# A change to a kernel

A Trainium2 kernel in raw Bass. Each change is traced through the code before it is run; then its result is given, and at the end why.

## The inputs

From the reference program:

~~~python
D_MODEL = 1024
BATCH = 1
SEQ = 512
DEPTH = 1
DEC_BATCH = 1
DEC_SEQ = 64
PAST_LEN = 512
CHUNK = 64
Q_BLOCK = 128
EPS = 1e-6
R_HEADS = 4
R_DK = 128
R_DV = 2 * R_DK
ROPE_BASE = 10000.0
D_HEADS = 4
D_DH = 128
D_DV = 2 * D_DH
R_QK_W = R_HEADS * R_DK
R_V_W = R_HEADS * R_DV
D_QK_W = D_HEADS * 2 * D_DH
D_V_W = D_HEADS * D_DV
SPLITS = (R_QK_W, R_QK_W, R_V_W, R_V_W, D_QK_W, D_QK_W, D_V_W, D_MODEL, D_MODEL)
SPLIT_POINTS = tuple(int(s) for s in np.cumsum(SPLITS)[:-1])
IN_W = int(sum(SPLITS))
N_GROUPS = 4
EXP_PER_GROUP = 4
N_EXPERTS = N_GROUPS * EXP_PER_GROUP
TOP_K = 2
D_FF = 512
kernel_name = "hybrid_retention_diffattn_hmoe_stream_step"
F32 = jnp.float32
_drawn_inputs = setup_inputs
def setup_inputs(seed: int = 0) -> dict:
    key = jax.random.key(seed)
    ks = jax.random.split(key, 32)
    nrm = lambda k, shape, scale: jax.random.normal(k, shape, F32) * scale
    gain = lambda k, shape: 1.0 + 0.02 * jax.random.normal(k, shape, F32)
    L = DEPTH
    return {
        "x_prompt": nrm(ks[0], (BATCH, SEQ, D_MODEL), 1.0),
        "x_sample": nrm(ks[1], (DEC_BATCH, DEC_SEQ, D_MODEL), 1.0),
        "cache_k": nrm(ks[2], (L, DEC_BATCH, PAST_LEN, D_HEADS, 2 * D_DH), 1.0),
        "cache_v": nrm(ks[3], (L, DEC_BATCH, PAST_LEN, D_HEADS, D_DV), 1.0),
        "state_ret": nrm(ks[4], (L, DEC_BATCH, R_HEADS, R_DK, R_DV), 1.0),
        "g_mix": gain(ks[5], (L, D_MODEL)),
        "w_in": nrm(ks[6], (L, D_MODEL, IN_W), D_MODEL ** -0.5),
        "g_q": gain(ks[7], (L, D_DH)),
        "g_k": gain(ks[8], (L, D_DH)),
        "lambda_q1": nrm(ks[9], (L, D_DH), 0.1),
        "lambda_k1": nrm(ks[10], (L, D_DH), 0.1),
        "lambda_q2": nrm(ks[11], (L, D_DH), 0.1),
        "lambda_k2": nrm(ks[12], (L, D_DH), 0.1),
        "g_ret": gain(ks[13], (L, R_DV)),
        "w_ret_o": nrm(ks[14], (L, R_V_W, D_MODEL), R_V_W ** -0.5),
        "g_sub": gain(ks[15], (L, D_DV)),
        "w_diff_o": nrm(ks[16], (L, D_V_W, D_MODEL), D_V_W ** -0.5),
        "w_out": nrm(ks[17], (L, D_MODEL, D_MODEL), D_MODEL ** -0.5),
        "g_ffn": gain(ks[18], (L, D_MODEL)),
        "w_group": nrm(ks[19], (L, D_MODEL, N_GROUPS), D_MODEL ** -0.5),
        "b_group": nrm(ks[20], (L, N_GROUPS), 0.01),
        "w_expert": nrm(ks[21], (L, D_MODEL, N_EXPERTS), D_MODEL ** -0.5),
        "b_expert": nrm(ks[22], (L, N_EXPERTS), 0.01),
        "w_gate": nrm(ks[23], (L, N_EXPERTS, D_MODEL, D_FF), D_MODEL ** -0.5),
        "w_up": nrm(ks[24], (L, N_EXPERTS, D_MODEL, D_FF), D_MODEL ** -0.5),
        "w_down": nrm(ks[25], (L, N_EXPERTS, D_FF, D_MODEL), D_FF ** -0.5),
    }
def setup_inputs(seed=0):
    import zlib
    import numpy as np
    out = dict(_drawn_inputs(seed))
    spreads = {}
    factors = {'g_k': 2.703,
     'g_ret': 2.899,
     'g_sub': 7.526,
     'b_group': 18.273,
     'b_expert': 16.227,
     'g_ffn': 3.097}
    for name, (base, spread) in spreads.items():
        noise = np.random.default_rng([zlib.crc32(name.encode()), seed]).standard_normal(out[name].shape)
        drawn = base * np.exp(spread * noise) if base else spread * noise
        out[name] = __import__('jax').numpy.asarray(drawn.astype(out[name].dtype))
    for name, factor in factors.items():
        out[name] = (out[name] * factor).astype(out[name].dtype)
    return out
~~~

## The kernel

This version passes the check below. Parts that the changes do not touch are left out, as marked.

~~~python
import math
import numpy as np
import concourse.bass as bass
from concourse import mybir
P = 128
D_MODEL = 1024
PROMPT = 512
SAMPLE = 64
PAST = 512
CHUNK = 64
TT = 5
PT = PROMPT // P
ROWS = TT * P
REAL = PROMPT + SAMPLE
EPS = 1e-6
H = 4
DK = 128
DV = 256
IN_W = 8192
KC = D_MODEL // P
COLS = 512
# ... lines 22 to 30 left out
BLK = 2048
# ... lines 32 to 37 left out
BPC = D_MODEL * COLS // P // BLK
# ... lines 39 to 45 left out
BLOCK = 32
STRIPS = P // BLOCK
# ... lines 48 to 53 left out
SECTION = [("k", 4096, 0), ("k", 4608, 512), ("q", 3072, 0), ("q", 3584, 512), ("rq", 0, 0), ("rk", 512, 0),
# ... lines 55 to 88 left out
        self.eng, self.sem, self.n, self.base = eng, sem, 0, 0
# ... lines 90 to 93 left out
def build(nc, a, o):
# ... lines 95 to 98 left out
    def at(name, shape, dt, offset):
        size = (2 if dt == mybir.dt.bfloat16 else 4) * int(np.prod(shape[1:]))
        end[0] = offset + (size + 31) // 32 * 32
        assert end[0] <= nc.sbuf_top, (name, end[0])
        return nc.alloc_sbuf_tensor_at(name, shape, dt, offset=offset)
# ... lines 104 to 110 left out
    s_hi = after("s_hi", [P, KC, ROWS], f32r)
    s_lo = after("s_lo", [P, KC, PROMPT], f32r)
# ... lines 113 to 135 left out
    X = end[0]
# ... lines 137 to 139 left out
    x_tok = at("x_tok", [P, TT, D_MODEL], f32, X + 30720)
# ... lines 141 to 147 left out
    od = at("od", [P, TT, D_MODEL], f32, X + 10240)
# ... lines 149 to 163 left out
    decay = at("decay", [P, H, P], f32, X + 30720)
    inter = after("inter", [P, H, P], f32)
    wk = after("wk", [P, TT, H], f32)
# ... lines 167 to 179 left out
    ro = at("ro", [P, TT, D_MODEL], f32, X + 77312)
    gate_at = [X + 45056, X + 58880, X, X + 30720, X + 98304]
    gate = [at(f"gate{i}", [P, TT, COLS], f32, gate_at[i]) for i in range(5)]
# ... lines 183 to 188 stand in the diff
    top = after("top", [P, 3], f32)
    neg_top = after("neg_top", [P, 2], f32)
# ... lines 191 to 209 left out
    raw_x = [at(f"raw_x{i}", [P, BLK], f32, at_) for i, at_ in enumerate(extra_at)]
    lo_x = [at(f"lo_x{i}", [P, BLK], f32r, at_) for i, at_ in enumerate(extra_at)]
# ... lines 212 to 221 left out
    x_hi, x_lo = at("x_hi", [P, KC, P], f32r, X + 98304), after("x_lo", [P, KC, P], f32r)
    silu = after("silu", [P, D_FF], f32)
    act_t = at("act_t", [P, D_FF], f32, X + 67072)
    y_exp0, y_exp1 = at("y_exp0", [P, D_MODEL], f32, X + 53248), at("y_exp1", [P, D_MODEL], f32, S_AT + 32768)
    y_exp = (y_exp0, y_exp1)
    rows_a = at("rows_a", [P, D_MODEL], f32, X + 93696)
# ... lines 228 to 235 left out
    ps = nc.alloc_psum_tensor("ps", [P, 8, COLS], f32)
    psf = ps[:, :, :].rearrange("p b c -> p (b c)")
    def scratch(name, rows, cols):
        return nc.dram_tensor(name, (rows, cols), f32, kind="Internal").ap()
    zT = {"k": scratch("zT_k", D_MODEL, ROWS), "q": scratch("zT_q", D_MODEL, ROWS),
          "rq": scratch("zT_rq", COLS, ROWS), "rk": scratch("zT_rk", COLS, ROWS)}
    z = {"rk": scratch("z_rk", ROWS, COLS),
# ... lines 243 to 248 stand in the diff
        return ap[t0 * P:t1 * P, c0:c1].rearrange("(t p) c -> p t c", p=P)
    def sem(name):
        return nc.alloc_semaphore(name)
    raw_full = [sem(f"raw_full{s}") for s in range(RAW)]
    hi_ready, lo_ready, blocks_used = sem("hi_ready"), sem("lo_ready"), sem("blocks_used")
    gmix_in, ident_in, gen_in, x_scaled = sem("gmix_in"), sem("ident_in"), sem("gen_in"), sem("x_scaled")
    raw_early, hi_early, lo_early = [sem(f"raw_early{i}") for i in range(3)], sem("hi_early"), sem("lo_early")
# ... lines 256 to 262 stand in the diff
    fold_ready, folded = sem("fold_ready"), sem("folded")
    z_ready, z_evacuated, z_staged = sem("z_ready"), sem("z_evacuated"), sem("z_staged")
# ... lines 265 to 276 left out
    rv_in = [sem("rv_in0"), sem("rv_in1")]
    st_loaded = sem("st_loaded")
# ... lines 279 to 285 stand in the diff
    wrs_ready, x2_squared, x2_rooted = sem("wrs_ready"), sem("x2_squared"), sem("x2_rooted")
    y_init, slots_empty = sem("y_init"), sem("slots_empty")
# ... lines 288 to 298 left out
    def chunk_block(n):
        c, half = divmod(n, BPC)
        if c < IN_CHUNKS:
            w, c0 = a["w_in"][0], SECTION[c][1]
        else:
            p, j = divmod(c - IN_CHUNKS, 2)
            w, c0 = a[("w_diff_o", "w_ret_o", "w_out")[p]][0], j * COLS
        return w[half * 512:(half + 1) * 512, c0:c0 + COLS].rearrange("(k p) c -> p k c", p=P)
# ... lines 307 to 330 left out
    def dense_hi(act, n):
        act.wait_ge(raw_full[dense_raw(n)], 16 * (n // WR + 1 if n < LAST else 1))
        if n >= LAST:
            act.wait_ge(p_evacuated, TT * (3 + n - LAST))
        elif n >= WR:
            act.wait_ge(blocks_used, n - WR + 1)
        nc.scalar.copy(hi_slots[dense_hi_at(n)], raw_slots[dense_raw(n)]).then_inc(hi_ready, 1)
    def dense_lo(dve, n):
        dve.wait_ge(hi_ready, n + 1)
        nc.vector.tensor_tensor(lo_slots[dense_raw(n)], raw_slots[dense_raw(n)], hi_slots[dense_hi_at(n)].bitcast(f32),
                                ALU.subtract).then_inc(lo_ready, 1)
    def split_hi(act, j, i, q):
# ... lines 343 to 350 left out
        nc.scalar.copy(hi_of(i, q), raw_of(i, q)).then_inc(hi_ready, 1)
# ... lines 352 to 363 left out
    def split_lo(dve, j, i, q):
        dve.wait_ge(hi_ready, number(j, i, q) + 1)
        nc.vector.tensor_tensor(lo_of(i, q), raw_of(i, q), hi_of(i, q).bitcast(f32),
                                ALU.subtract).then_inc(lo_ready, 1)
    def wait_product(eng, ready, chunks_before, c, t):
        if t < TT - 1:
            eng.wait_ge(ready, (TT - 1) * (c - chunks_before) + t + 1)
        else:
            eng.wait_ge(blocks_used, BPC * (c + 1))
    def out_unit(x, t):
        return TT * x + t if x < 4 else 4 * TT + 2 * ORDER.index(t) + x - 4
    def wait_out(eng, x, t):
        if x < 4:
            wait_product(eng, p_ready, IN_CHUNKS, IN_CHUNKS + x, t)
        elif t != ORDER[-1]:
            eng.wait_ge(p_ready, 4 * (TT - 1) + 2 * ORDER.index(t) + x - 3)
        else:
            eng.wait_ge(blocks_used, BPC * (IN_CHUNKS + x + 1))
# ... lines 382 to 392 left out
    def values_split(h, t):
        return (TT + PT) * h + sum(len(V_TILES[k]) for k in range(t + 1))
    def value_parts(h, t, cached):
        if cached:
            return vc_tok[:, t, :], vc_hi[:, t, :], vc_lo[:, t, :]
        rows = slice(0, P if t < PT else SAMPLE)
# ... lines 399 to 403 left out
    def scores_view(g):
# ... lines 405 to 407 left out
        return psf[:, 2 * COLS:2 * COLS + 2 * (PAST + SAMPLE)].rearrange("p (m c) -> p m c", m=2)
    def z_bank(u):
        return u if u < 8 else u % 2
    def source_unit(s, t):
        return 2 * TT * (s - 1) + 2 * (ORDER.index(t) if s == 4 else t)
# ... lines 413 to 415 left out
    def first_count(i, early, whole):
        return (whole, 1 if i == 2 else 2) if i in (2, 4) else (early, (1, 2, None, 3)[i])
    def first_block(t, i):
        k0, k1 = FIRST_PARTS[i]
        return t[:, k0 // 4, k0 % 4 * COLS:((k1 - 1) % 4 + 1) * COLS]
    def source_column(s, t, half):
# ... lines 422 to 427 stand in the diff
    def _(sp):
        def dense_load(n):
            if n == LAST:
                sp.wait_ge(state_stored, 32 * H)
            elif n > LAST:
                sp.wait_ge(src_ready, 2 * TT)
            elif n >= WR:
                sp.wait_ge(blocks_used, n - WR + 1)
# ... lines 436 to 442 stand in the diff
            if i == 0:
                sp.dma_start(gmix_col[:, :], a["g_mix_col"]).then_inc(gmix_in, 16)
            if i >= 2:
                sp.dma_start(first_block(raw, i).rearrange("p (k c) -> p k c", k=k1 - k0),
                             chunk_block(k0 // 4)[:, k0 % 4:(k1 - 1) % 4 + 1, :]).then_inc(first_landed(i), 16)
        dense_load(2)
# ... lines 449 to 455 stand in the diff
            i = DVE_CHUNKS.index(c)
            kind, _, c0 = SECTION[c]
            sp.wait_ge(z_turned, i + 1)
            for q in range(STRIPS):
                columns = zT[kind][c0:c0 + COLS, :].rearrange("(j a) (t q b) -> q a t j b", a=BLOCK, q=STRIPS, b=BLOCK)
# ... lines 461 to 467 stand in the diff
            g = n - FILL_AT
            if 0 <= g < NG:
                e = EPG * g
                sp.dma_start(x_slots[e * CAP:(e + EPG) * CAP, :].rearrange("(e c) x -> c e x", e=EPG)[0:P, :, :],
                             a["c_empty"][g % 2].unsqueeze(1).to_broadcast([P, EPG, XW])).then_inc(slots_empty, 16)
            elif g == NG:
                both = a["c_empty"].rearrange("s p x -> (s p) x")
                sp.dma_start(x_slots[PAD:PAD + 2 * P, :], both).then_inc(slots_empty, 16)
                sp.dma_start(y_dram[SINK:SINK + 2 * P, :], both[:, 0:D_MODEL]).then_inc(y_init, 16)
        def expert_load(j, i, q, e, kind, part):
            m = expert_block(i, q)
            if j is None and m < RAW:
# ... lines 480 to 485 stand in the diff
                elif m == SPL:
                    sp.wait_ge(y_init, 16 * TT)
                    sp.wait_ge(sample_kept, 16)
                    sp.wait_ge(row_ready, TT)
                    sp.wait_ge(x_loaded[1], 16)
                elif m == SPL + 2:
                    sp.wait_ge(x_loaded[0], 16)
            else:
                sp.wait_ge(blocks_used, number(0 if j is None else j, i, q) - RAW + 1)
# ... lines 495 to 501 left out
            sp.dma_start(dst, src).then_inc(full_of(i, q), 16)
        def keep_x2(t):
            sp.wait_ge(p_evacuated, x2_done(t))
            sp.dma_start(y_dram[t * P:(t + 1) * P, :], x2[:, t, :]).then_inc(sample_kept if t == PT else y_init, 16)
        def expert_pass(j):
            for i in range(NE):
                for q, (kind, part) in enumerate((("w_up", 0), ("w_up", 1), ("w_gate", 0), ("w_gate", 1))):
                    expert_load(j, i, q if i else 2 + q, i, kind, part)
                if j is None and i == 0:
# ... lines 511 to 517 left out
        sp.wait_ge(npass_ready, 1)
# ... lines 519 to 522 left out
        sp.wait_ge(y_half_landed, 16)
        for k in range(2):
            sp.wait_ge(y_scattered[k], 16 * (NE // 2))
    @block.gpsimd
    def _(pool):
# ... lines 528 to 544 left out
        def load_values(h):
            lo, up = h * DV, (h + 1) * DV
            dma(v_tok[:, h % 2, 0:PT, :], tiles(z["v"], lo, up, 0, PT)).then_inc(v_in[h % 2], 16)
            dma(v_tok[0:SAMPLE, h % 2, PT, :], z["v"][PROMPT:REAL, lo:up]).then_inc(v_in[h % 2], 16)
# ... lines 549 to 558 left out
        def store_states(h):
            pool.wait_ge(state_evacuated, TT * (h + 1))
            dma(o["s_prompt"][h], st_out[:, 0, :]).then_inc(state_stored, 16)
            dma(o["s_sample"][h], st_out[:, 1, :]).then_inc(state_stored, 16)
        def load_gate(kind, half, i):
            c0 = half * COLS
            dma(gate[i][:, :, :], tiles(z[kind], c0, c0 + COLS)).then_inc(gate_in[i], 16)
        def load_residual(t):
            if t == 0:
                for k in range(2):
                    dma(res0[k][:, :], a["x_prompt"][0, 0:P, k * COLS:(k + 1) * COLS]).then_inc(res_in[0], 16)
            elif t < PT:
                dma(rows_out[:, t, 0:D_MODEL], a["x_prompt"][0, t * P:(t + 1) * P, :]).then_inc(res_in[t], 16)
            else:
                dma(rows_out[0:SAMPLE, t, 0:D_MODEL], a["x_sample"][0]).then_inc(res_in[t], 16)
        for c, (kind, _, c0) in enumerate(SECTION[0:PURE]):
# ... lines 575 to 586 left out
            elif kind in "kv":
                dma(tiles(z[kind], c0, c0 + COLS, 0, PT), stage[c % 3][:, 0:PT, :]).then_inc(stage_stored[c % 3], 16)
                dma(z[kind][PROMPT:REAL, c0:c0 + COLS], stage[c % 3][0:SAMPLE, PT, :])\
                    .then_inc(stage_stored[c % 3], 16)
            else:
                dma(tiles(z[kind], c0, c0 + COLS), stage[c % 3][:, :, :]).then_inc(stage_stored[c % 3], 16)
# ... lines 593 to 599 left out
        for u in range(TT * PURE, TT * IN_CHUNKS):
# ... lines 601 to 603 left out
            if g < UNITS:
# ... lines 605 to 616 left out
                if g == 15:
# ... lines 618 to 624 left out
                    dma(decay[:, :, :], c_ret[:, 0:H * P].rearrange("p (h c) -> p h c", h=H)).then_inc(ret_in, 16)
# ... lines 626 to 634 left out
            else:
# ... lines 636 to 641 left out
                if t == PT and h + 2 < H:
# ... lines 643 to 646 left out
                if t == 0 and h >= 1:
                    pool.wait_ge(state_evacuated, TT * h)
                    load_state(h)
                    if h + 1 < H:
                        load_ret_values(h + 1)
                    store_states(h - 1)
                if r == 17:
                    pool.wait_ge(kw_ready, H)
                    pool.wait_ge(s_ready, TT * (H - 1))
# ... lines 656 to 658 left out
            kind, _, c0 = SECTION[c]
            pool.wait_ge(z_evacuated, u + 1)
            dma(z[kind][t * P:(t + 1) * P, c0:c0 + COLS], ring[:, t, :]).then_inc(ring_stored[t], 16)
# ... lines 662 to 665 left out
        for k in range(TT):
            pool.wait_ge(ring_stored[k], 16 * (IN_CHUNKS - PURE))
# ... lines 668 to 673 stand in the diff
        pool.wait_ge(src_ready, TT)
        dma(count_up[:, :], a["c_count"]).then_inc(router_in, 16)
# ... lines 676 to 678 left out
        pool.wait_ge(src_ready, 2 * TT)
        load_gate("gr", 1, 2)
# ... lines 681 to 687 stand in the diff
            rows = P if t < PT else SAMPLE
            if n == TT - BY_PRODUCT:
                pool.wait_ge(dispatched, 16 * 2 * n)
                pool.wait_ge(sample_kept, 16)
                dma(rows_a[:, :], x_slots[CAP * EXPERT[0]:CAP * EXPERT[0] + P, 0:D_MODEL]).then_inc(rows_a_in, 16)
# ... lines 693 to 762 left out
    def _(act):
# ... lines 764 to 769 left out
        def lower_half(bank):
            nc.scalar.copy(fold[:, :], ps[SAMPLE:P, bank, :]).then_inc(fold_ready, 1)
# ... lines 772 to 775 left out
        def first_hi(i):
            act.wait_ge(first_landed(i), 16)
            nc.scalar.copy(first_block(w_hi, i), first_block(raw, i)).then_inc(first_count(i, hi_early, hi_ready)[0], 1)
        def tokens_hi(i):
# ... lines 780 to 782 left out
            for k in range(*FIRST_PARTS[i]):
                nc.scalar.activation(s_hi[:, k, 0:REAL], xT[:, k, :], ACT.Copy, scale=gmix_col[:, k:k + 1])\
                    .then_inc(xThi_ready, 1)
        def source_hi(s, t, halves=(0, 1)):
# ... lines 787 to 801 stand in the diff
                                 accum_out=stat[:, 0, t, 0:1]).then_inc(x_squared, 1)
# ... lines 803 to 876 left out
        def square_x2(t):
            rows = slice(0, P if t < PT else SAMPLE)
            act.wait_ge(p_evacuated, x2_done(t))
# ... lines 880 to 907 left out
        def values_hi(h, t):
# ... lines 909 to 911 left out
            for k, cached in V_TILES[t]:
# ... lines 913 to 916 left out
                src, hi, _ = value_parts(h, k, cached)
                nc.scalar.copy(hi, src).then_inc(vhi_ready, 1)
# ... lines 919 to 935 left out
        for r in range(UNITS):
            h, t = divmod(r, TT)
            c = PURE + H + h
# ... lines 939 to 946 left out
            evacuate_z(c, t)
# ... lines 948 to 958 stand in the diff
            if x == 0:
                act.wait_ge(z_evacuated, TT * IN_CHUNKS)
            else:
                act.wait_ge(p_evacuated, TT * x if x < 5 else out_unit(4, PT) + 1)
            lower_half(out_unit(x, PT) % 2)
        for x in range(4):
            c = IN_CHUNKS + x
            for t in range(TT):
                if t in (1, 2):
                    dense_hi(act, 2 * c + 1 + t)
                if x == 0 and t == 3:
# ... lines 970 to 981 stand in the diff
                square_x2(ORDER[n - 1])
                source_hi(4, ORDER[n - 1])
# ... lines 984 to 989 left out
            if n == PT:
                source_hi(4, t, (0,))
            if n:
                exps(ORDER[n - 1])
        source_hi(4, ORDER[PT], (1,))
# ... lines 995 to 999 left out
        def x_parts(i, e):
            for half in range(2):
# ... lines 1002 to 1004 left out
                nc.scalar.copy(x_hi[:, 4 * half:4 * half + 4, :],
# ... lines 1006 to 1009 left out
        def act_hi(i, e):
            act.wait_ge(a_tr, e + 1)
            nc.scalar.copy(a_parts(i)[0], ps[:, 4, :].rearrange("p (k c) -> p k c", k=FK)).then_inc(ahi_ready, 1)
# ... lines 1013 to 1070 left out
    def _(dve):
# ... lines 1072 to 1080 left out
        def source_lo(s, t, halves=(0, 1)):
            for half in halves:
                u = source_unit(s, t) + half
                dve.wait_ge(shi_ready, u + 1)
                ks, rows = slice(4 * half, 4 * half + 4), P if t < PT else SAMPLE
                c0 = source_column(s, t, half)
                hi = s_hi[:, ks, c0:c0 + rows]
# ... lines 1088 to 1093 stand in the diff
        def sum_dense(c):
            sum_halves(z_bank(TT * c + PT), c).then_inc(folded, 1)
# ... lines 1096 to 1098 left out
        v.memset(x_tok[SAMPLE:P, PT, :], 0.0).then_inc(x_padded, 1)
        def tokens_lo(i):
            for k in range(*FIRST_PARTS[i]):
                dve.wait_ge(xThi_ready, k + 1)
                v.scalar_tensor_tensor(s_lo[:, k, :], xT[:, k, 0:PROMPT], gmix_col[:, k:k + 1],
                                       s_hi[:, k, 0:PROMPT].bitcast(f32), ALU.mult, ALU.subtract)
                v.scalar_tensor_tensor(s_hi[:, k, REAL:ROWS], xT[:, k, PROMPT:REAL], gmix_col[:, k:k + 1],
                                       s_hi[:, k, PROMPT:REAL].bitcast(f32), ALU.mult, ALU.subtract)\
                    .then_inc(xTlo_ready, 1)
        def first_lo(i):
            dve.wait_ge(*first_count(i, hi_early, hi_ready))
            v.tensor_tensor(first_block(w_lo, i), first_block(raw, i), first_block(w_hi, i).bitcast(f32),
                            ALU.subtract).then_inc(first_count(i, lo_early, lo_ready)[0], 1)
# ... lines 1112 to 1119 left out
        ask_root(stat[:, 0, :, :], D_MODEL)
# ... lines 1121 to 1149 left out
        for c, (kind, _, _) in enumerate(SECTION[0:PURE]):
# ... lines 1151 to 1155 left out
            for t in range(TT):
# ... lines 1157 to 1163 left out
                if kind in ("rq", "rk"):
# ... lines 1165 to 1174 left out
                    v.tensor_tensor(x_a, rot_tmp[:, 0], rot_tmp[:, 1], ALU.subtract).then_inc(dve_step, 1)
# ... lines 1176 to 1188 left out
        def mixed(u):
# ... lines 1190 to 1195 left out
            v.scalar_tensor_tensor(p1, p1, coef[:, u, 0:1], p2, ALU.mult, ALU.subtract).then_inc(mix_ready, 1)
        def mixed_low(u):
            for k in range(mix_uses(u)):
# ... lines 1199 to 1201 left out
                if k == 0:
                    v.tensor_tensor(aT_lo[:, 0:n, :], bank[:, 0:n * P].rearrange("p (k c) -> p k c", k=n),
                                    aT_hi[:, 0:n, :].bitcast(f32), ALU.subtract).then_inc(mix_low, 1)
                else:
                    v.tensor_tensor(aT_lo[0:SAMPLE, PT, :], bank[0:SAMPLE, 0:P],
                                    aT_hi[0:SAMPLE, PT, :].bitcast(f32), ALU.subtract).then_inc(mix_low, 1)
        def values_lo(h, t):
            for n, (k, cached) in enumerate(V_TILES[t]):
                dve.wait_ge(vhi_ready, values_split(h, t) - len(V_TILES[t]) + n + 1)
                src, hi, lo = value_parts(h, k, cached)
                v.tensor_tensor(lo, src, hi.bitcast(f32), ALU.subtract).then_inc(vlo_ready, 1)
        def keep_o(u):
# ... lines 1214 to 1217 left out
            v.tensor_copy(od[:, t, h * DV:(h + 1) * DV], ps[:, 7, 0:DV]).then_inc(o_copied, 1)
# ... lines 1219 to 1241 left out
        def norm_attention(t):
            for h, ins in enumerate(head_norm(od, t, gsub)):
# ... lines 1244 to 1246 left out
                else:
                    ins.then_inc(src_ready, 1)
        def keep_state(r):
# ... lines 1250 to 1253 left out
            elif t < PT:
                dve.wait_ge(state_evacuated, r)
                if t == PT - 1 and h:
                    dve.wait_ge(state_stored, 32 * h)
# ... lines 1258 to 1266 left out
        for r in range(UNITS):
            h, t = divmod(r, TT)
            c = PURE + H + h
# ... lines 1270 to 1287 left out
            if r == 3:
                take_root()
                own(v.tensor_scalar(stat[:, 3, :, :], stat[:, 3, :, :], 1.0 - LAM_INIT, None, ALU.mult))
# ... lines 1291 to 1296 stand in the diff
                keep_o(UNITS - 1)
            dve.wait_ge(ro_ready, r + 1)
# ... lines 1299 to 1306 stand in the diff
        def gated_ro(t):
            for ins in head_norm(ro, t, gret):
                own(ins)
            for k in range(2):
                dve.wait_ge(gate_in[2 + k], 16)
                part = ro[:, t, k * COLS:(k + 1) * COLS]
                ins = v.tensor_tensor(part, part, gate[2 + k][:, t, :], ALU.mult)
                ins.then_inc(*((dve_step, 1) if k == 0 else (src_ready, 1)))
# ... lines 1315 to 1321 left out
        def router_weights():
            dve.wait_ge(router_in, 80)
            dve.wait_ge(src_ready, TT)
            own(v.tensor_tensor(w_r[:, :, :], w_r[:, :, :], gffn_col[:, :].unsqueeze(2).to_broadcast([P, KC, NR]),
                                ALU.mult))
            own(v.tensor_copy(w_rs[:, :, 0:NR], w_r[:, :, :]))
            v.tensor_tensor(w_rs[:, :, NR:2 * NR], w_r[:, :, :], w_rs[:, :, 0:NR].bitcast(f32), ALU.subtract)\
                .then_inc(wrs_ready, 1)
        def evacuate_out(x, t):
# ... lines 1331 to 1336 left out
            rows, cols = slice(0, P if t < PT else SAMPLE), slice(k * COLS, (k + 1) * COLS)
# ... lines 1338 to 1344 left out
            if p == 0:
                v.tensor_tensor(out, product_t, g_t, ALU.mult).then_inc(p_evacuated, 1)
            elif p == 1:
                own(v.tensor_tensor(g_t, product_t, g_t, ALU.mult))
                v.tensor_tensor(out, out, g_t, ALU.add).then_inc(p_evacuated, 1)
            else:
                v.tensor_tensor(x2[rows, t, cols], product_t, g_t, ALU.add).then_inc(p_evacuated, 1)
        for x in range(4):
            c = IN_CHUNKS + x
            for t in range(TT):
# ... lines 1355 to 1357 left out
                if t in (1, 2):
# ... lines 1359 to 1372 stand in the diff
                                   gffn[rows, :], ALU.mult, ALU.mult)
        def root_of_tile(t):
            rows = slice(0, P if t < PT else SAMPLE)
            dve.wait_ge(x2_rooted, ORDER.index(t) + 1)
            own(v.reciprocal(x2_rms[rows, 1, t:t + 1], x2_rms[rows, 0, t:t + 1]))
        def choose(t):
            rows = slice(0, P if t < PT else SAMPLE)
# ... lines 1380 to 1407 left out
        def place_first(t):
            rows = slice(0, P if t < PT else SAMPLE)
# ... lines 1410 to 1417 left out
        def place_rows(t):
            rows = slice(0, P if t < PT else SAMPLE)
            w_out = rows_out[rows, t, D_MODEL + 1:D_MODEL + 1 + NE]
# ... lines 1421 to 1428 left out
            own(v.scalar_tensor_tensor(w_out, pair[rows, 1, :], w_pair[rows, 2:3], w_out, ALU.mult, ALU.add))
# ... lines 1430 to 1435 stand in the diff
        for n, t in enumerate(ORDER):
            if n:
                source_lo(4, ORDER[n - 1])
# ... lines 1439 to 1446 left out
            if n == PT:
                source_lo(4, t, (0,))
# ... lines 1449 to 1452 left out
        source_lo(4, ORDER[PT], (1,))
# ... lines 1454 to 1459 left out
        def count_slots():
# ... lines 1461 to 1467 left out
            own(v.tensor_scalar(left[:, :], totals, pad16[:, 0:1], float(PAD), ALU.subtract, ALU.add))
# ... lines 1469 to 1475 left out
        def row_notes(i):
# ... lines 1477 to 1482 left out
            v.tensor_copy(slot_w[:, i:i + 1], x_exp[i % 2][:, D_MODEL + 1 + EXPERT[i]:D_MODEL + 2 + EXPERT[i]]).then_inc(meta_ready, 1)
        def x_parts(i, e):
            for half in range(2):
# ... lines 1486 to 1489 left out
                v.tensor_tensor(x_lo[:, part, :],
                                ps[:, rows_bank(e, half), :].rearrange("p (k c) -> p k c", k=4),
                                x_hi[:, part, :].bitcast(f32), ALU.subtract).then_inc(xlo_ready, 1)
# ... lines 1493 to 1495 left out
        def act_lo(i, e):
            dve.wait_ge(ahi_ready, e + 1)
            v.tensor_tensor(a_parts(i)[1], ps[:, 4, :].rearrange("p (k c) -> p k c", k=FK),
                            a_parts(i)[0].bitcast(f32), ALU.subtract).then_inc(alo_ready, 1)
# ... lines 1500 to 1510 left out
        before = [own.n]
# ... lines 1512 to 1539 left out
        before[0] = own.n
# ... lines 1541 to 1545 left out
    def _(pe):
        mm, transpose = nc.tensor.matmul, nc.tensor.transpose
# ... lines 1548 to 1556 stand in the diff
                    last = transpose(ps[:, source_bank(u), k * P:(k + 1) * P], src[:, col:col + P], ident)
                last.then_inc(src_transposed, 1)
        def dense(s, c, t, ready, within=None):
# ... lines 1560 to 1562 left out
            if s:
                pe.wait_ge(slo_ready, 2 * TT * (s - 1) + 2 * (t + 1))
            if u >= 8:
                if u < 10:
                    pe.wait_ge(z_evacuated, u - 7)
                elif u < TT * IN_CHUNKS + 2:
                    pe.wait_ge(z_evacuated, u - 1)
                else:
                    pe.wait_ge(p_evacuated, u - TT * IN_CHUNKS - 1)
            bank, rows = ps[:, z_bank(u), :], slice(t * P, (t + 1) * P)
            for k in range(KC):
                half, kk = divmod(k, 4)
                n, cols = BPC * c + half, slice(kk * COLS, (kk + 1) * COLS)
# ... lines 1576 to 1578 left out
                if t < PT:
                    last = product(bank, s_hi[:, k, rows], s_lo[:, k, rows], w_h, w_l, k == 0, k == KC - 1)
                else:
                    mm(bank, s_hi[:, k, rows], w_h, start=k == 0, stop=False)
                    last = mm(bank, s_hi[:, k, rows], w_l, start=False, stop=k == KC - 1)
                if ends and kk == 3:
                    last.then_inc(blocks_used, 1)
                if k == 3 and within is not None:
# ... lines 1587 to 1717 left out
        def tile_state(r):
            h, t = divmod(r, TT)
            pe.wait_ge(kw_ready, h + 1)
            if r:
                pe.wait_ge(state_evacuated, r)
# ... lines 1723 to 1731 stand in the diff
                transposed_mix(UNITS - 1)
            ret_scores(r)
            dense(0, PURE + H + h, t, z_ready)
            if r == 0:
# ... lines 1736 to 1749 stand in the diff
                pe.wait_ge(p_evacuated, x2_done(t))
                source(4, t, x2[:, t, :])
        def logits(t, halves=(0, 1)):
            out = ps[:, 2, t * 2 * NR:(t + 1) * 2 * NR]
            pe.wait_ge(slo_ready, source_unit(4, t) + halves[-1] + 1)
            for k in range(4 * halves[0], 4 * halves[-1] + 4):
                rows = slice(source_column(4, t, k // 4), source_column(4, t, k // 4) + P)
                last = mm(out, s_hi[:, k, rows], w_rs[:, k, :], start=k == 0, stop=t == PT and k == KC - 1)
                if t < PT:
                    last = mm(out, s_lo[:, k, rows], w_rs[:, k, :], start=False, stop=k == KC - 1)
# ... lines 1760 to 1769 left out
        def route(n):
            if n:
                next_source(5, ORDER[n - 1])
            if n >= 2:
                positions(n - 2)
# ... lines 1775 to 1784 stand in the diff
            if n == 0:
                next_source(3, PT)
            else:
                logits(ORDER[n - 1])
            if n == PT:
                pe.wait_ge(p_evacuated, out_unit(4, t) + 1)
                source(4, t, x2[:, t, :], (0,))
            dense(3, IN_CHUNKS + 5, t, p_ready)
        def rows_of(half, k):
            return slice(4 * half * P + k, 4 * (half + 1) * P, 4)
# ... lines 1795 to 1807 left out
        pe.wait_ge(p_evacuated, x2_done(ORDER[PT]))
        source(4, ORDER[PT], x2[:, ORDER[PT], :], (1,))
# ... lines 1810 to 1812 left out
        for half in range(2):
            placed_rows(1, half)
        positions(PT)
        for half in range(2):
# ... lines 1817 to 1822 left out
        def rows_in(j, i):
# ... lines 1824 to 1937 left out
~~~

## The check

Each version is built for the chip and then run in the instruction-level simulator with its race detector on. The run must end, and the outputs must be finite and agree with the reference within bounds. A version can fail by a data race, a semaphore race, a deadlock, NaN or inf, wrong values, a read of memory that it has not written, or a refusal by the build. The simulator fills memory that was never written with NaN and refuses most reads of bytes that still belong to an earlier tile.

## Change 1, to the kernel above

~~~diff
--- before.py
+++ after.py
@@ -183,6 +183,8 @@
     res0 = [at("res00", [P, COLS], f32, X + 53248), at("res01", [P, COLS], f32, X + 67072)]
     gffn = at("gffn", [P, D_MODEL], f32, X + 40960)
     md, x2 = od, ro
+    od_turned = [at("od_turned0", [P, D_MODEL], f32, X + 98304), at("od_turned1", [P, D_MODEL], f32, X + 102400)]
+    ro_turned = [at("ro_turned0", [P, D_MODEL], f32, X + 69120), at("ro_turned1", [P, D_MODEL], f32, X + 73216)]
     rows_out = at("rows_out", [P, TT, XW], f32, X + 9600)
     assert end[0] <= X + 30720
     lt = at("lt", [P, NR], f32, X + 38912)
@@ -243,6 +245,7 @@
          "rv": scratch("z_rv", ROWS, D_MODEL), "rg": scratch("z_rg", ROWS, D_MODEL),
          "gr": scratch("z_gr", ROWS, D_MODEL), "gd": scratch("z_gd", ROWS, D_MODEL),
          "k": o["k_new"], "v": o["v_new"]}
+    src_T = [None] + [scratch(f"src_T{s}", TT * D_MODEL, P) for s in (1, 2, 3)]
     x_slots = scratch("x_slots", PAD + 2 * P, XW)
     y_dram = o["y"]
     def tiles(ap, c0, c1, t0=0, t1=TT):
@@ -256,7 +259,7 @@
     xT_in = [sem(f"xT_in{i}") for i in range(len(FIRST_PARTS))]
     warm_ready, xThi_ready, xTlo_ready = sem("warm_ready"), sem("xThi_ready"), sem("xTlo_ready")
     rot_in, ret_in, router_in = sem("rot_in"), sem("ret_in"), sem("router_in")
-    x_in = [sem(f"x_in{t}") for t in range(TT)]
+    rows_in = [sem(f"rows_in{t}") for t in range(TT)]
     x_padded, x_squared, ms_ready, rms_ready = sem("x_padded"), sem("x_squared"), sem("ms_ready"), sem("rms_ready")
     shi_ready, slo_ready = sem("shi_ready"), sem("slo_ready")
     act_step, dve_step, pool_step = sem("act_step"), sem("dve_step"), sem("pool_step")
@@ -279,7 +282,8 @@
     s_ready, s_decayed, kw_ready, qint_ready = sem("s_ready"), sem("s_decayed"), sem("kw_ready"), sem("qint_ready")
     ro_ready, ro_squared, ro_copied = sem("ro_ready"), sem("ro_squared"), sem("ro_copied")
     state_ready, state_evacuated, state_stored = sem("state_ready"), sem("state_evacuated"), sem("state_stored")
-    src_ready, src_transposed = sem("src_ready"), sem("src_transposed")
+    src_ready, src_transposed, src_turned = sem("src_ready"), sem("src_transposed"), sem("src_turned")
+    src_stored = [sem("src_stored0"), sem("src_stored1")]
     gate_in = [sem(f"gate_in{i}") for i in range(5)]
     gate_opened, res_in = sem("gate_opened"), [sem(f"res_in{t}") for t in range(TT)]
     p_ready, p_evacuated = sem("p_ready"), sem("p_evacuated")
@@ -422,6 +426,21 @@
         return (ORDER[0] if s == 4 and t == ORDER[PT] and half == 0 else t) * P
     def source_bank(u):
         return 5 + u % 2
+    BY_PE = source_unit(3, PT)
+    def turned_source(s, t, c0, c1):
+        if s == 3:
+            return ro[:, t, c0:c1]
+        return (od_turned if s == 1 else ro_turned)[t % 2][:, c0:c1]
+    def stored_source(s, t, half=0):
+        tiles_of = [k for k in range(PT if s == 3 else TT) if k % 2 == t % 2 and k <= t]
+        strips = sum(STRIPS if k < PT else SAMPLE // BLOCK for k in tiles_of)
+        whole = 2 * STRIPS + (SAMPLE // BLOCK if t % 2 == PT % 2 else 0)
+        return 16 * (whole * min(s - 1, 2) + 2 * STRIPS * half + strips)
+    def landed_source(s, t, half=0):
+        return 16 * (s + 1 + half)
+    def source_rows(s, t):
+        rows = P if t < PT else SAMPLE
+        return (od if s != 2 else ro)[:, t, :].rearrange("p (k c) -> p k c", k=KC)[:, :, 0:rows]
     block = nc.Block()
     block.__enter__()
     @block.sync
@@ -436,7 +455,7 @@
             sp.dma_start(raw_slots[dense_raw(n)].rearrange("p (k c) -> p k c", k=4), chunk_block(n))\
                 .then_inc(raw_full[dense_raw(n)], 16)
         def load_x(t):
-            sp.dma_start(x_tok[:, t, :], a["x_prompt"][0, t * P:(t + 1) * P, :]).then_inc(x_in[t], 16)
+            sp.dma_start(x_tok[:, t, :], a["x_prompt"][0, t * P:(t + 1) * P, :]).then_inc(rows_in[t], 16)
         for i, (k0, k1) in enumerate(FIRST_PARTS):
             sp.dma_start(xT[:, k0:k1, :], a["x_T"][k0 * P:k1 * P, :].rearrange("(k p) c -> p k c", p=P))\
                 .then_inc(xT_in[i], 16)
@@ -449,7 +468,7 @@
         dense_load(3)
         for t in range(PT):
             load_x(t)
-        sp.dma_start(x_tok[0:SAMPLE, PT, :], a["x_sample"][0]).then_inc(x_in[PT], 16)
+        sp.dma_start(x_tok[0:SAMPLE, PT, :], a["x_sample"][0]).then_inc(rows_in[PT], 16)
         sp.dma_start(ident, a["c_gen"][:, 0:P]).then_inc(ident_in, 16)
         sp.dma_start(gen[:, P:], a["c_gen"][:, P:]).then_inc(gen_in, 16)
         def store_turned(c):
@@ -461,7 +480,33 @@
                 blocks = turned[i % 2][q * BLOCK:(q + 1) * BLOCK, :, :].rearrange("a t (j b) -> a t j b", b=BLOCK)
                 for t in range(TT):
                     sp.dma_start(columns[q][:, t], blocks[:, t]).then_inc(turned_stored[i % 2], 16)
+        def reload_sources(s, ts, n_turned, half=None):
+            c0, c1 = (0, D_MODEL) if half is None else (half * COLS, (half + 1) * COLS)
+            for i, t in enumerate(ts):
+                sp.wait_ge(src_turned, n_turned + i + 1)
+                blocks = turned_source(s, t, c0, c1)
+                columns = src_T[s][t * D_MODEL + c0:t * D_MODEL + c1, :]\
+                    .rearrange("(j a) (q b) -> q a j b", a=BLOCK, q=STRIPS, b=BLOCK)
+                for q in range(STRIPS if t < PT else SAMPLE // BLOCK):
+                    sp.dma_start(columns[q], blocks[q * BLOCK:(q + 1) * BLOCK, :].rearrange("a (j b) -> a j b", b=BLOCK))\
+                        .then_inc(src_stored[t % 2], 16)
+            for t in ts[-2:]:
+                sp.wait_ge(src_stored[t % 2], stored_source(s, t, half or 0))
+            for t in ts:
+                sp.dma_start(source_rows(s, t)[:, c0 // P:c1 // P, :],
+                             src_T[s][t * D_MODEL + c0:t * D_MODEL + c1, 0:P if t < PT else SAMPLE]
+                             .rearrange("(k p) c -> p k c", p=P)).then_inc(rows_in[t], 16)
         for n in range(4, N0):
+            if n == BPC * 15:
+                reload_sources(1, (0, 1), 0)
+            if n == BPC * 16:
+                reload_sources(1, (2, 3, 4), 2)
+            if n == BPC * 18:
+                reload_sources(2, (0, 1, 2), TT)
+            if n == BPC * 19:
+                reload_sources(2, (3, 4), TT + 3)
+            if n == BPC * 20:
+                reload_sources(3, (0, 1, 2, 3), 2 * TT, 0)
             dense_load(n)
             if n % BPC == 1 and n // BPC - 3 in DVE_CHUNKS:
                 store_turned(n // BPC - 3)
@@ -480,6 +525,8 @@
                 if m < 2:
                     sp.wait_ge(p_evacuated, TT * (m + 1))
                 elif m < WR:
+                    if m == 2:
+                        reload_sources(3, (0, 1, 2, 3), 2 * TT + PT, 1)
                     sp.wait_ge(blocks_used, LAST - 2)
                 elif m < SPL:
                     sp.wait_ge(blocks_used, LAST - 1 + m - WR)
@@ -668,6 +715,8 @@
         load_gate("rg", 0, 2)
         load_gate("gd", 1, 1)
         pool.wait_ge(ro_squared, UNITS)
+        for t in (3, PT):
+            pool.wait_ge(src_stored[t % 2], stored_source(1, t))
         load_gate("gr", 0, 4)
         store_states(H - 1)
         dma(gffn[:, :], a["g_ffn"][0].partition_broadcast(P)).then_inc(router_in, 16)
@@ -681,7 +730,10 @@
         pool.wait_ge(p_evacuated, 2 * TT)
         load_residual(0)
         for t in range(1, TT):
-            pool.wait_ge(src_transposed, source_unit(3, t) + 2)
+            if t < PT:
+                pool.wait_ge(slo_ready, source_unit(3, t) + 2)
+            else:
+                pool.wait_ge(src_transposed, 2)
             load_residual(t)
         pool.wait_ge(slots_empty, 16 * (NG + 1))
         for n, t in enumerate(ORDER):
@@ -787,15 +839,21 @@
             rows = P if t < PT else SAMPLE
             for half in halves:
                 u = source_unit(s, t) + half
-                act.wait_ge(src_transposed, u + 1)
+                act.wait_ge(src_transposed, u - BY_PE + 1)
                 if len(halves) == 1 and half == 0:
                     act.wait_ge(logits_ready, 1)
                 c0 = source_column(s, t, half)
                 nc.scalar.copy(s_hi[:, 4 * half:4 * half + 4, c0:c0 + rows],
                                ps[:, source_bank(u), :].rearrange("p (k c) -> p k c", k=4)[:, :, 0:rows])\
                     .then_inc(shi_ready, 1)
+        def loaded_hi(s, t):
+            rows = P if t < PT else SAMPLE
+            if s > 1:
+                wait_out(act, 2 * s - 3, t)
+            act.wait_ge(rows_in[t], landed_source(s, t, 1 if s == 3 else 0))
+            nc.scalar.copy(s_hi[:, :, t * P:t * P + rows], source_rows(s, t)).then_inc(shi_ready, 2)
         def square_x(t):
-            act.wait_ge(x_in[t], 16)
+            act.wait_ge(rows_in[t], 16)
             if t:
                 act.wait_ge(x_squared, t)
             nc.scalar.activation(sq_x[:, :], x_tok[:, t, :], ACT.Square,
@@ -948,11 +1006,11 @@
             if r < 2:
                 square_o(UNITS - 2 + r)
             if r >= 16:
-                source_hi(1, r - 16)
+                loaded_hi(1, r - 16)
             if r >= 1:
                 square_ro(r - 1)
         square_ro(UNITS - 1)
-        source_hi(1, PT)
+        loaded_hi(1, PT)
         root()
         def lower_half_of(x):
             wait_out(act, x, PT)
@@ -970,12 +1028,13 @@
                     open_gate(1)
                 if x == 3 and t == 3:
                     dense_hi(act, LAST)
-                if x % 2 == 1 and t >= 1:
-                    source_hi(2 + x // 2, t - 1)
-                if x == 2 and t == 0:
-                    source_hi(2, PT)
+                if x % 2 == 1 and t >= 2:
+                    loaded_hi(2 + x // 2, t - 2)
+                if x == 2 and t < 2:
+                    loaded_hi(2, 3 + t)
             lower_half_of(x)
         dense_hi(act, LAST + 1)
+        loaded_hi(3, 3)
         source_hi(3, PT)
         for n, t in enumerate(ORDER):
             if n:
@@ -1088,6 +1147,19 @@
                 lo = s_lo[:, ks, c0:c0 + rows] if t < PT else s_hi[:, ks, c0 + rows:c0 + 2 * rows]
                 v.tensor_tensor(lo, ps[:, source_bank(u), :].rearrange("p (k c) -> p k c", k=4)[:, :, 0:rows],
                                 hi.bitcast(f32), ALU.subtract).then_inc(slo_ready, 1)
+        def loaded_lo(s, t):
+            rows, c0 = P if t < PT else SAMPLE, t * P
+            dve.wait_ge(shi_ready, source_unit(s, t) + 2)
+            hi = s_hi[:, :, c0:c0 + rows]
+            lo = s_lo[:, :, c0:c0 + rows] if t < PT else s_hi[:, :, c0 + rows:c0 + 2 * rows]
+            v.tensor_tensor(lo, source_rows(s, t), hi.bitcast(f32), ALU.subtract).then_inc(slo_ready, 2)
+        def turn_source(s, t, half=None):
+            c0, c1 = (0, D_MODEL) if half is None else (half * COLS, (half + 1) * COLS)
+            rows = slice(0, P if t < PT else SAMPLE)
+            if s < 3 and t >= 2:
+                dve.wait_ge(src_stored[t % 2], stored_source(s, t - 2))
+            v.transpose(turned_source(s, t, c0, c1)[rows], (od if s != 2 else ro)[rows, t, c0:c1])\
+                .then_inc(src_turned, 1)
         def sum_halves(bank, n):
             dve.wait_ge(fold_ready, n + 1)
             return v.tensor_tensor(fold[:, :], ps[0:SAMPLE, bank, :], fold[:, :], ALU.add)
@@ -1291,6 +1363,8 @@
                 dve.wait_ge(o_copied, UNITS)
             if r in (4, 6, 8, 10, 12):
                 norm_attention((r - 4) // 2)
+                dve.wait_ge(src_ready, (r - 4) // 2 + 1)
+                turn_source(1, (r - 4) // 2)
             if t == PT:
                 sum_dense(c)
             if r == 0:
@@ -1299,8 +1373,8 @@
             v.tensor_copy(ro[:, t, h * DV:(h + 1) * DV], ps[:, 7, 0:DV]).then_inc(ro_copied, 1)
             keep_state(r)
             if r >= 16:
-                source_lo(1, r - 16)
-        source_lo(1, PT)
+                loaded_lo(1, r - 16)
+        loaded_lo(1, PT)
         dve.wait_ge(ro_squared, UNITS)
         dve.wait_ge(ro_copied, UNITS)
         ask_root(stat[:, 4, :, :], DV)
@@ -1359,14 +1433,21 @@
                     dense_lo(dve, 2 * c + 1 + t)
                 if x == 0:
                     gated_ro(t)
+                    if t == 1:
+                        dve.wait_ge(state_stored, 32 * H)
+                    dve.wait_ge(src_ready, TT + t + 1)
+                    turn_source(2, t)
+                if x >= 2 and t < PT:
+                    dve.wait_ge(p_evacuated, TT * x + t + 1)
+                    turn_source(3, t, x - 2)
                 if x == 2 and t == 3:
                     router_weights()
                 if x == 3 and t == 3:
                     dense_lo(dve, LAST)
-                if x % 2 == 1 and t >= 1:
-                    source_lo(2 + x // 2, t - 1)
-                if x == 2 and t == 0:
-                    source_lo(2, PT)
+                if x % 2 == 1 and t >= 2:
+                    loaded_lo(2 + x // 2, t - 2)
+                if x == 2 and t < 2:
+                    loaded_lo(2, 3 + t)
         def rows_of_tile(t):
             rows = slice(0, P if t < PT else SAMPLE)
             v.scalar_tensor_tensor(rows_out[rows, t, 0:D_MODEL], x2[rows, t, :], x2_rms[rows, 1, t:t + 1],
@@ -1430,6 +1511,7 @@
             v.tensor_copy(dest[rows, t, :], dest_f[rows, :]).then_inc(row_ready, 1)
         v.memset(sel[:, PT, :], 0.0)
         dense_lo(dve, LAST + 1)
+        loaded_lo(3, 3)
         source_lo(3, PT)
         v.memset(rows_out[:, :, D_MODEL + 1 + NE:XW], 0.0)
         v.tensor_copy(rows_out[:, :, D_MODEL:D_MODEL + 1], tok_id.unsqueeze(2))
@@ -1548,9 +1630,9 @@
         def source(s, t, src, halves=(0, 1)):
             for half in halves:
                 u = source_unit(s, t) + half
-                if u == 0:
+                if u == BY_PE:
                     pe.wait_ge(tr_evacuated, len(mixes))
-                if u >= 2:
+                if u >= BY_PE + 2:
                     pe.wait_ge(slo_ready, u - 1)
                 for k in range(4):
                     col = (4 * half + k) * P
@@ -1723,9 +1805,6 @@
             rows, cols = (P, slice(0, DV)) if t < PT else (SAMPLE, slice(DV, 2 * DV))
             mm(ps[:, 4, cols], kw[0:rows, t, :], rv_tok[0:rows, h % 2, t, :], start=True, stop=True)\
                 .then_inc(state_ready, 1)
-        def attended_source(t):
-            pe.wait_ge(src_ready, t + 1)
-            source(1, t, od[:, t, :])
         for r in range(UNITS):
             h, t = divmod(r, TT)
             if r == 0:
@@ -1736,14 +1815,8 @@
                 weighted_values(UNITS - 1)
             ret_out(r)
             tile_state(r)
-            if r >= 16:
-                attended_source(r - 16)
-        attended_source(PT)
         def next_source(x, t):
-            if x == 1:
-                pe.wait_ge(src_ready, TT + t + 1)
-                source(2, t, ro[:, t, :])
-            elif x == 3:
+            if x == 3:
                 pe.wait_ge(p_evacuated, TT * x + t + 1)
                 source(3, t, md[:, t, :])
             else:
@@ -1775,10 +1848,6 @@
         for x in range(4):
             for t in range(TT):
                 dense(1 + x // 2, IN_CHUNKS + x, t, p_ready)
-                if x % 2 == 1 and t >= 1:
-                    next_source(x, t - 1)
-                if x == 2 and t == 0:
-                    next_source(1, PT)
         pe.wait_ge(wrs_ready, 1)
         for n, t in enumerate(ORDER):
             dense(3, IN_CHUNKS + 4, t, p_ready, within=lambda: route(n))
~~~

### Trace

1. The hunks in order.
- Buffers: `od_turned0/1` at X+98304 and X+102400, `ro_turned0/1` at X+69120 and X+73216, 4096 bytes each.
- DRAM: `src_T[1..3]`, each 5120 by 128.
- Semaphores: `x_in` becomes `rows_in`; `src_turned` and `src_stored[0..1]` are new.
- Helpers: `BY_PE`, `turned_source`, `stored_source`, `landed_source`, `source_rows`.
- SP: the `rows_in` renames, `reload_sources`, five calls in the dense loop, and one call at expert block m == 2.
- Pool: waits on `src_stored` before `gate[4]`; residual waits move to `slo_ready` and `src_transposed`.
- ACT: `source_hi` is rebased by `BY_PE`; `loaded_hi` replaces most of its calls.
- DVE: `loaded_lo` and `turn_source` are added, with calls in the r loop (`turn_source` at r = 4..12, `loaded_lo` at r >= 16), after it, in the x loop and after that.
- PE: transposes of sources 1, 2 and most of 3 are removed.

2. Layout of the transpose. VectorE transposes 32x32 blocks, as the Trainium skill's VectorE page says, so out[q*32+a, j*32+b] = in[q*32+b, j*32+a]. The store sends that element to `columns[q][a, j, b]`, row j*32+a, column q*32+b of `src_T`. Row is feature and column is token, so the DRAM copy is the full transpose. For a half, c0 = 512 gives j = 0..15 over 512 columns, and the rows `t * D_MODEL + c0` agree. `"(k p) c -> p k c"` puts feature k*128+p on partition p, which matches `source_rows`. For t = 4, two strips are stored and columns 0:64 are loaded: every byte loaded was stored.

3. Counts of `src_stored`. For s = 1, odd t: tile 1 gives 64, tile 3 gives 128. Even t: 64, 128, 160. `whole` is 8 odd and 10 even. For s = 2: t = 1 is 192, t = 3 is 256, t = 4 is 320. For s = 3, half 0: t = 2 is 16*(20+8) = 448 and t = 3 is 16*(16+8) = 384; half 1 adds 128 to each. Can a wait be met by a later tile's increments? In `turn_source(1, 2)` the wait is 64, and tile 2's stores are issued only after its own `src_turned`, which follows that wait. The SP waits at `ts[-2:]` cover every store issued on each parity. The counts hold.

4. Overlap of `od_turned` with `gate[4]`, X+98304..X+108544. The pool waits for `stored_source(1, 3)` = 128 and `stored_source(1, PT)` = 160 before `load_gate("gr", 0, 4)`, so the stores have read the tiles. Closed. `ro_turned0` begins at X+69120, where gate1 ends (X+58880+10240), and `ro_turned1` ends at X+77312, where `ro` begins. What lies there earlier is in left-out lines; DVE waits `state_stored` only at t == 1, so the extent of the state buffer cannot be settled here.

5. Source 1 through the loops. `turn_source(1, k)` runs at r = 4, 6, 8, 10, 12, giving `src_turned` 1..5. SP waits for 2 before block 30 and for 5 before block 32. With c = PURE + H + h and the last input chunk being 15 (the `BPC * 16` call sits where output chunks begin), r = 12 uses chunk 14, blocks 28 and 29, already loaded. `loaded_hi(1, 0)` at r = 16 waits `rows_in[0]` >= 16*2 = 32: 16 from `load_x`, 16 from the reload. No cycle here.

6. Source 2. Turns run at x = 0, t = 0..4: `src_turned` 6..10. SP waits for 6, 7, 8 before block 36 and 9, 10 before block 38. x = 0 needs blocks 32 and 33 and x = 1 needs 34 and 35, so DVE can reach those turns. `loaded_lo(2, 0)` first comes at x = 1, t = 2, after all five turns. `rows_in` reaches 48, matching 16*(2+1). This also runs through.

7. Source 3, half 0. At x = 2, t = 0..3, `turn_source(3, t, 0)` gives `src_turned` 11..14. SP, before block 40, waits for 2*TT+1..2*TT+4 = 11..14. The loads raise `rows_in[0..3]` to 64. x = 2 uses blocks 36 and 37 and splits 38 and 39, all issued before this call, so DVE is not blocked by SP there. The only source readers at x = 2 are `loaded_lo(2, 3)` and `loaded_lo(2, 4)`, which need 48. Writing `ro[:, 0, 0:512]` at x = 2, t = 0 stands behind DVE's own wait for `p_evacuated` >= 11, an increment that DVE makes after `loaded_lo(2, 0)`, and that waited on ACT's copy through `shi_ready`. Fine.

8. Source 3, half 1: can the reload finish before its first reader? The readers are ACT and DVE at x = 3:
`if x % 2 == 1 and t >= 2:` `loaded_hi(2 + x // 2, t - 2)`, so x = 3, t = 2 calls `loaded_hi(3, 0)`. It waits `rows_in[0] >= landed_source(3, 0, 1)` = 16*(3+1+1) = 80. `rows_in[0]` stands at 64; the missing 16 can only come from `reload_sources(3, (0, 1, 2, 3), 2 * TT + PT, 1)`.
That call has n_turned = 14. Its first loop goes over all four tiles and waits `src_turned` >= 15, 16, 17, 18. Only after that loop, and after the `src_stored` waits, does the third loop issue any `rows_in` load. So tile 0's load needs `src_turned` = 18.

9. Who raises `src_turned` to 18? DVE, `turn_source(3, t, x - 2)` at x = 3: t = 0 gives 15, t = 1 gives 16, t = 2 gives 17, t = 3 gives 18. At x = 3, t = 2 DVE runs `turn_source(3, 2, 1)`, then in the same trip `loaded_lo(3, 0)`. That begins `dve.wait_ge(shi_ready, source_unit(3, 0) + 2)` = 20+2 = 22. Before ACT's `loaded_hi(3, 0)`, `shi_ready` is 10 for source 1 and 10 for source 2: 20. DVE therefore stops before the t = 3 trip, with `src_turned` at 17.

10. Is there any escape? `src_turned` is new and incremented only in `turn_source`; its totals are 5 + 5 + 4 + 3 = 17 at this point. `rows_in` is incremented only by the initial loads and the reload. ACT increments `shi_ready` for source 3 only in `loaded_hi(3, ·)` and later calls, and ACT itself sits at tile 0. PE can go on with x = 3, but raises none of these three. So SP waits for DVE's turn of tile 3, DVE for ACT's copy of tile 0, and ACT for SP's load of tile 0. The cycle depends on no timing.

11. Remaining places. `BY_PE` = 20+8 = 28; `source_hi(3, PT)` waits `src_transposed` 1 and 2, and the pool's `src_transposed` >= 2 for t = 4 agrees. For t < 4 it waits `slo_ready` >= source_unit(3, t)+2. These lie beyond the stop.

12. Weighing. The closed cycle at x = 3, t = 2 is certain on every schedule; the unseen state buffer beside `ro_turned0` is only a possibility. The forecast is that the run stops with SP short of `src_turned` 18, ACT short of `rows_in[0]` 80 and DVE short of `shi_ready` 22.

Verdict before the run: it deadlocks (chance of passing: 3 in 100).

### Result

The version deadlocked.

~~~text
DeadlockException: Deadlock detected!
simulate(): machine quiescent with 5 timeline(s) still parked — deadlock:
  Core 0: DVE waits for ACT, ACT waits for SP, SP waits for DVE.
  The program has branches, so an instruction said to be still to come may never run.
  Core 0: DVE is stuck at I-5835 (EventSemaphore, just before kernel.py:1155): shi_ready (Sem144) is 20 and must be >= 22. ACT I-3077 (TensorCopy, kernel.py:854) would add 2, but comes 1 instruction after I-3076, where ACT is stuck; 15 more instructions would add to it.
  Core 0: ACT is stuck at I-3076 (EventSemaphore, just before kernel.py:854): rows_in0 (Sem135) is 64 and must be >= 80. SP I-542 (DMACopy, kernel.py:496) would add 16, but comes 5 instructions after I-536, where SP is stuck.
  Core 0: SP is stuck at I-536 (DMACopy, kernel.py:491): src_turned (Sem202) is 17 and must be >= 18. DVE I-5843 (StreamTranspose, kernel.py:1161) would add 1, but comes 5 instructions after I-5835, where DVE is stuck.
  Core 0: PL is stuck at I-1399 (DMACopy, kernel.py:618): slo_ready (Sem145) is 20 and must be >= 24. DVE I-5836 (TensorTensor, kernel.py:1155) would add 2, but comes 1 instruction after I-5835, where DVE is stuck; 15 more instructions would add to it.
  Core 0: PE is stuck at I-10397 (EventSemaphore, just before kernel.py:389): slo_ready (Sem145) is 20 and must be >= 22. DVE I-5836 (TensorTensor, kernel.py:1155) would add 2, but comes 1 instruction after I-5835, where DVE is stuck; 15 more instructions would add to it.
~~~

## Trying a fix

Steps 8 to 10 found this circle: DVE at `shi_ready` 20 of 22, ACT at `rows_in0` 64 of 80, SP at `src_turned` 17 of 18. The `m == 2` reload must load tiles 0 and 1 on turn 16, before asking for turns 17 and 18.

~~~diff
--- before.py
+++ after.py
@@ -527,5 +527,6 @@
                 elif m < WR:
                     if m == 2:
-                        reload_sources(3, (0, 1, 2, 3), 2 * TT + PT, 1)
+                        reload_sources(3, (0, 1), 2 * TT + PT, 1)
+                        reload_sources(3, (2, 3), 2 * TT + PT + 2, 1)
                     sp.wait_ge(blocks_used, LAST - 2)
                 elif m < SPL:
~~~

Tiles 0 and 1 now load on turns 15 and 16, which DVE makes before `loaded_lo(3, 0)`; turn 18 precedes `loaded_lo(3, 1)`, so tiles 2 and 3 follow. The first call waits for `src_stored` 512 and 448, the second for 576 and 512, each matching the stores issued. Half 0 needs no split, as no source 3 reader stands in x = 2. A later fault in unseen overlaps or the expert part remains possible, but the counts make a pass likely. Chance of passing: 84 in 100.

The patched version failed with a data race.

~~~text
RaceCondition: Single-core race (core 0)
WRITE(rows_out_131) without proper synchronization with prior op READ(od_85) which is DVE instruction #622, but this WRITE is only synchronized with DVE instructions through #621.
Prior Instruction I-5859 : DVE TensorTensor out=[dt.float32r@s_lo_53_set+256:[[4096, 128], [512, 8], [1, 128]]] in=[dt.float32@od_85_set+2048:[[5120, 128], [1, 1024]], dt.float32@s_hi_52_set+256:[[5120, 128], [640, 8], [1, 128]]] op=AluOpType.subtract  update:S[slo_ready]+=2
Current Instruction I-5869 : DVE Memset out=[dt.float32@rows_out_131_set+1041:[[5280, 128], [1056, 5], [1, 15]]] mode=Const constant=0 
~~~

### A second try, on top of the first

The circle of the first try is gone; a fault it hid now shows. I-5859, DVE #622, is `loaded_lo(3, 2)`: it reads `od` tile 2, bytes X+18432 to X+22528. I-5869 is the memset of `rows_out[:, :, D_MODEL + 1 + NE:XW]`. With a row of 1056 words, tile 2's 15 words from 1041 lie at X+22212 to X+22272, inside that read. DVE's order alone gives no synchronization, and DVE is known done only through #621. The change set this off with `loaded_lo`, which makes DVE a reader of `od`. The tails of tiles 0, 1 and 3 also lie in their `od` tiles, and the `tok_id` copy and `rows_of_tile` follow. One wait on DVE's own `slo_ready` before the memset, after `source_lo(3, PT)`, serves all of them; `source_unit(3, PT) + 2` is 30, which counts every increment made so far.

~~~diff
--- before.py
+++ after.py
@@ -1515,4 +1515,5 @@
         loaded_lo(3, 3)
         source_lo(3, PT)
+        dve.wait_ge(slo_ready, source_unit(3, PT) + 2)
         v.memset(rows_out[:, :, D_MODEL + 1 + NE:XW], 0.0)
         v.tensor_copy(rows_out[:, :, D_MODEL:D_MODEL + 1], tok_id.unsqueeze(2))
~~~

The 30 comes from 14 calls of `loaded_lo` at 2 each and two single increments in `source_lo(3, PT)`, all earlier in DVE's stream, so the wait ends. It orders the reads of `od` before the memset and before all later writes to `rows_out`. `od` tile 4 is read by PE and covered by `src_transposed`. The pool's residual loads wait for the same reads already. What remains is a further same-engine overlap in left-out lines of the routing or expert part. Chance of passing: 82 in 100.

The patched version passed the check.

The run confirms the split and the added wait as a pair; neither hunk was tested alone in a passing run, and the patched version was not run on a chip. The patch cures both faults. It gives up the single batch of half 1, and DVE now waits for its own `slo_ready` before the memset; tile 0 and 1 loads no longer need turns 17 and 18. The first try's "must load tiles 0 and 1 on turn 16" is too strict: DVE makes turn 17 before `loaded_lo(3, 0)`, so only the demand for turn 18 closed the circle. "makes DVE a reader of `od`" is false: `norm_attention` read it on DVE before; new are the late reads of source 3.

## Why change 1 failed

The first fault goes by the rule that each engine passes its waits in its own program order: a load must not stand behind a wait for a turn that DVE makes only after its own wait which depends on that load. Before the change PE took source 3 tile by tile straight from `md`, so no batch lay between.

The second goes by another rule: DVE's program order does not show that an earlier DVE read has finished, so the check asks for a wait that proves it or an explicit drain before a later DVE write to those bytes. No run shows what a chip would do at this place. Before the change PE read source 3, and DVE's wait for ACT's copy of the last transpose stood behind all those reads. `loaded_lo` moved the last reads to DVE, with no such wait before the memset.

The Trainium skill's page on debugging hangs lists unsatisfiable semaphore waits as a cause of hangs, so a chip would hang on the first fault too (not run).

The trace in hindsight. Steps 8 to 10 decided the first failure; their numbers recount correctly and match the message.

Step 4 is false in "DVE waits `state_stored` only at t == 1": `keep_state` also has `dve.wait_ge(state_stored, 32 * h)`, for t == PT - 1 and h nonzero. The value at t == 1 is 32 * H.

Step 4 left the earlier contents of the `ro_turned` bytes open because of left-out lines. The pass of the patched version shows only that the check accepts this placement.

Step 11's "These lie beyond the stop" is false for Pool's wait, 22 + 2 = 24 at t = 1: Pool is parked on it. The step also passed over the memset of `rows_out` that follows the new `loaded_lo(3, 3)`; the race that the deadlock hid lay between this memset and the read of `loaded_lo(3, 2)`.

Step 7 is false in "The only source readers at x = 2 are `loaded_lo(2, 3)` and `loaded_lo(2, 4)`": ACT's `loaded_hi(2, 3)` and `loaded_hi(2, 4)` read there too, and they hold the waits for 48. The step's conclusion stands.

To carry over. When a batched reload waits for several producer steps before issuing any load, check that the producing engine can finish the whole batch before it reaches the first wait that depends on that reload. When a read moves to another engine, check also every later write to those bytes, including writes by that same engine.
